# A change to a kernel

A Trainium2 kernel in raw Bass. Each change is traced through the code before it is run; then its result is given, and at the end why.

## The inputs

From the reference program:

~~~python
D_MODEL = 1024
BATCH = 1
SEQ = 512
DEPTH = 2
GRID_W = 64
CTX_LEN = 256
N_MIXERS = 4
EPS = 1e-6
ROPE_BASE = 10000.0
FOURIER_GROUPS = 8
DIFF_HEADS = 8
DIFF_HEAD_DIM = 64
DIFF_Q_BLOCK = 128
SSD_D_INNER = 2 * D_MODEL
SSD_HEAD_DIM = 64
SSD_HEADS = SSD_D_INNER // SSD_HEAD_DIM
SSD_STATE = 128
SSD_GROUPS = 8
SSD_CONV = 5
SSD_CONV_DIM = SSD_D_INNER + 2 * SSD_GROUPS * SSD_STATE
SSD_IN_DIM = SSD_D_INNER + SSD_CONV_DIM + 2 * SSD_HEADS
HGRN_HEAD_DIM = 128
HGRN_HEADS = D_MODEL // HGRN_HEAD_DIM
SCAN_CHUNK = 64
PEER_HEADS = 8
PEER_N_KEYS = 128
PEER_EXPERTS = PEER_N_KEYS ** 2
PEER_KEY_DIM = 256
PEER_TOPK = 16
PEER_BLOCK = 128
kernel_name = "hybrid_prefix_dit_fnet_diffattn_ssd_hgrn2_peer"
_drawn_inputs = setup_inputs
def setup_inputs(seed: int = 0) -> dict:
    key = jax.random.key(seed)
    ks = iter(jax.random.split(key, 40))
    D = D_MODEL
    def nrm(shape, scale):
        return jax.random.normal(next(ks), shape, jnp.float32) * scale
    def n_of(kind):
        return len(range(kind, DEPTH, N_MIXERS))
    nA, nB, nC, nD = n_of(0), n_of(1), n_of(2), n_of(3)
    dt0 = jnp.exp(jax.random.uniform(next(ks), (nC, 2, SSD_HEADS), jnp.float32,
                                     math.log(1e-3), math.log(1e-1)))
    return {
        "x": nrm((BATCH, SEQ, D), 1.0),
        "c": nrm((BATCH, D), 1.0),
        "ctx": nrm((BATCH, CTX_LEN, D), 1.0),
        "c_ctx": nrm((D,), 1.0),
        "w_mod": nrm((DEPTH, D, 6 * D), 0.5 * D ** -0.5),
        "b_mod": nrm((DEPTH, 6 * D), 0.02),
        "norm_g": 1.0 + nrm((DEPTH, 2, D), 0.02),
        "four_w_out": nrm((nA, D, D), D ** -0.5),
        "diff_w_in": nrm((nB, D, 3 * D), D ** -0.5),
        "diff_lam": nrm((nB, 4, DIFF_HEAD_DIM), 0.1),
        "diff_norm_g": 1.0 + nrm((nB, 2 * DIFF_HEAD_DIM), 0.02),
        "diff_w_out": nrm((nB, D, D), D ** -0.5),
        "ssd_w_in": nrm((nC, D, SSD_IN_DIM), D ** -0.5),
        "ssd_conv_w": nrm((nC, SSD_CONV, SSD_CONV_DIM), SSD_CONV ** -0.5),
        "ssd_conv_b": nrm((nC, SSD_CONV_DIM), 0.02),
        "ssd_a_log": jnp.log(jax.random.uniform(next(ks), (nC, 2, SSD_HEADS), jnp.float32, 1.0, 16.0)),
        "ssd_dt_bias": dt0 + jnp.log(-jnp.expm1(-dt0)),
        "ssd_d": 1.0 + nrm((nC, SSD_HEADS), 0.1),
        "ssd_norm_g": 1.0 + nrm((nC, SSD_D_INNER), 0.02),
        "ssd_w_out": nrm((nC, SSD_D_INNER, D), SSD_D_INNER ** -0.5),
        "hgrn_w_in": nrm((nD, D, 5 * D), D ** -0.5),
        "hgrn_lb": nrm((DEPTH, D), 0.1),
        "hgrn_norm_g": 1.0 + nrm((nD, D), 0.02),
        "hgrn_w_out": nrm((nD, D, D), D ** -0.5),
        "peer_wq": nrm((DEPTH, D, PEER_HEADS * PEER_KEY_DIM), D ** -0.5),
        "peer_keys": nrm((DEPTH, PEER_HEADS, 2, PEER_N_KEYS, PEER_KEY_DIM // 2), (PEER_KEY_DIM // 2) ** -0.5),
        "peer_u": nrm((DEPTH, PEER_EXPERTS, D), D ** -0.5),
        "peer_v": nrm((DEPTH, PEER_EXPERTS, D), 0.25),
        "final_g": 1.0 + nrm((D,), 0.02),
    }
def setup_inputs(seed=0):
    import zlib
    import numpy as np
    out = dict(_drawn_inputs(seed))
    spreads = {}
    factors = {'norm_g': 5.468, 'diff_lam': 2.69, 'diff_norm_g': 24.586, 'final_g': 7.412}
    for name, (base, spread) in spreads.items():
        noise = np.random.default_rng([zlib.crc32(name.encode()), seed]).standard_normal(out[name].shape)
        drawn = base * np.exp(spread * noise) if base else spread * noise
        out[name] = __import__('jax').numpy.asarray(drawn.astype(out[name].dtype))
    for name, factor in factors.items():
        out[name] = (out[name] * factor).astype(out[name].dtype)
    return out
~~~

## The kernel

This version passes the check below. Parts that the changes do not touch are left out, as marked.

~~~python
import concourse.bass as bass
from concourse import mybir
P = 128
D = 1024
KD = D // P
SEQ, CTX = 512, 256
LT, CT = SEQ // P, CTX // P
NT = LT + CT
GRID_W = 64
GROUPS = 8
HEADS, HEAD_DIM = 8, 64
ROPE_BASE = 10000.0
PEER_HEADS = 8
# ... lines 14 to 23 left out
X_AT = 0
MOD2_AT = 6144
MOD1_AT = 12288
# ... lines 27 to 31 left out
IDENT_AT = 30824
NORM_G_AT = 30952
ROW_AT = 33000
BIAS_AT = 34536
# ... lines 36 to 38 left out
AB_AT = 48872
DFT_C_AT = 51944
HT_AT = 18432
V_AT = 24576
KT_AT = 30952
QT_AT = 37096
WIN_AT = 41192
ROPE_AT = 49384
ROT_AT = 49896
PROB_AT = 18432
# ... lines 49 to 54 stand in the diff
HNEXT_AT = 13312
PHT_AT = 14336
DIAG_AT = 15360
QT1_AT = 16384
CAND_AT = 16640
IDX_AT = 17152
PIDENT_AT = 17664
SMALL_AT = 17792
KEYS_AT = 18152
WQ_AT = 20200
# ... lines 65 to 67 left out
def build(nc, x, cc, w_mod, b_mod, norm_g, four_w, diff_w_in, diff_lam, diff_g, diff_w_out, peer_wq,
          keys_t, experts, final_g, dft_l, dft_c, dft_g, rope, ident, iota, out):
    F32, BF16, U32 = mybir.dt.float32, mybir.dt.bfloat16, mybir.dt.uint32
    ALU, ACT, AX = mybir.AluOpType, mybir.ActivationFunctionType, mybir.AxisListType
    ds = bass.ds
    A = nc.alloc_sbuf_tensor("arena", [P, ARENA], F32)
    PS = nc.alloc_psum_tensor("ps", [P, 8 * 512], F32)
    def at(off, *shape):
        n = 1
        for s in shape:
            n *= s
        v = A[:, off:off + n]
        if len(shape) == 2:
            v = v.rearrange("p (a b) -> p a b", b=shape[1])
        if len(shape) == 3:
            v = v.rearrange("p (a b c) -> p a b c", b=shape[1], c=shape[2])
        return v
    def bank(b, n=512):
        return PS[:, b * 512:b * 512 + n]
    X = at(X_AT, NT, D)
    ident_sb = at(IDENT_AT, P)
# ... lines 89 to 93 left out
    lam = pers[:, 48:56]
    eps = pers[:, 56:57]
# ... lines 96 to 98 left out
    ossq = pers[:, 88:96]
    orstd = pers[:, 96:104]
    sems = {}
    def sem(name):
        if name not in sems:
            sems[name] = nc.alloc_semaphore(name)
        return sems[name]
    def wait(eng, name, value):
        if not (isinstance(value, int) and value <= 0):
            eng.wait_ge(sem(name), value)
    sel = at(SEL_AT, 2 * P)[0:2, :]
    def modulation(i):
        n = f"m{i}_"
        wm = w_mod[i].rearrange("(k p) n -> p k n", p=P)
        bias = at(BIAS_AT, 6 * D)
        gains = at(NORM_G_AT, 2, D)
        NB = 3
        with nc.Block() as block:
            @block.sync
            def _(sp):
                if i == 0:
                    sp.dma_start(c_in, cc).then_inc(sem("c_in"), 16)
                sp.dma_start(sel, ident_rows).then_inc(sem(n + "tables"), 16)
                sp.dma_start(ident_sb, ident).then_inc(sem(n + "tables"), 16)
                sp.dma_start(bias[0:2, :], b_mod[i:i + 1, :].to_broadcast([2, 6 * D])).then_inc(sem(n + "bias"), 16)
                sp.dma_start(gains, norm_g[i:i + 1, :, :].to_broadcast([P, 2, D])).then_inc(sem(n + "gains"), 16)
                for ch in range(12):
                    wait(sp, n + "product", ch - NB + 1)
                    sp.dma_start(at(WMOD_AT + 4096 * (ch % NB), KD, 512), wm[:, :, ch * 512:(ch + 1) * 512]
                                 ).then_inc(sem(n + f"w{ch % NB}"), 16)
                    if i == 0 and ch == 3:
                        sp.dma_start(X, x.rearrange("(t p) d -> p t d", p=P)).then_inc(sem("x_in"), 16)
                    if i == 0 and ch == 5:
                        sp.dma_start(at(DFT_L_AT, 4096), dft_l).then_inc(sem("dft_in"), 16)
                        sp.dma_start(at(DFT_G_AT, 256), dft_g).then_inc(sem("dft_in"), 16)
            @block.tensor
            def _(pe):
                pe.wait_ge(sem("silu"), 1)
                pe.wait_ge(sem(n + "tables"), 32)
                def spread_rows(ch):
                    pe.wait_ge(sem(n + "row"), ch + 1)
                    wait(pe, n + "spread_out", ch - 1)
                    for s in range(2):
                        last = nc.tensor.matmul(bank(2 + 2 * (ch % 2) + s), sel[:, s * P:(s + 1) * P],
                                                at(ROW_AT + 512 * (ch % NB), 512)[0:2, :], start=True, stop=True)
                    last.then_inc(sem(n + "spread"), 1)
                for ch in range(12):
                    pe.wait_ge(sem(n + f"w{ch % NB}"), 16 * (ch // NB + 1))
                    wait(pe, n + "row", ch - 1)
                    w = at(WMOD_AT + 4096 * (ch % NB), KD, 512)
                    for k in range(KD):
                        last = nc.tensor.matmul(bank(ch % 2)[0:2, :], silu_c[:, k, :], w[:, k, :],
                                                start=(k == 0), stop=(k == KD - 1))
# ... lines 152 to 156 left out
            def _(dve):
                dve.wait_ge(sem(n + "bias"), 16)
                for ch in range(12):
                    dve.wait_ge(sem(n + "product"), ch + 1)
                    wait(dve, n + "spread", ch - NB + 1)
                    nc.vector.tensor_tensor(at(ROW_AT + 512 * (ch % NB), 512)[0:2, :], bank(ch % 2)[0:2, :],
                                            bias[0:2, ch * 512:(ch + 1) * 512], ALU.add
                                            ).then_inc(sem(n + "row"), 1)
            @block.scalar
            def _(act):
# ... lines 167 to 170 left out
                for ch in range(12):
                    kind, half = ch // 2, ch % 2
                    base = (MOD1_AT if kind < 3 else MOD2_AT) + (kind % 3) * 2 * D
# ... lines 174 to 189 left out
    def mod_row(base, kind, stream):
        return at(base + kind * 2 * D + stream * D, D)
# ... lines 192 to 197 left out
    def fourier_layer():
# ... lines 199 to 205 left out
        def chan_out(act, g):
            act.wait_ge(sem("f_chan"), g + 1)
            nc.scalar.copy(YT[:, g, 0:SEQ], bank(3))
            nc.scalar.copy(YT[:, g, SEQ:], bank(4, 256)).then_inc(sem("f_chan_out"), 1)
        with nc.Block() as block:
            @block.sync
            def _(sp):
                sp.dma_start(at(DFT_C_AT, 1024), dft_c).then_inc(sem("dftc_in"), 16)
                sp.dma_start(wout, four_w.rearrange("(k p) n -> p k n", p=P)).then_inc(sem("wout_in"), 16)
            @block.scalar
            def _(act):
                act.wait_ge(sem("x_in"), 16)
                act.wait_ge(sem("eps"), 1)
                square_sums(NT, at(TMP_AT - 2048, D), "f_rms")
                for g in range(GROUPS):
                    act.wait_ge(sem("f_token"), g + 1)
                    wait(act, "f_chan", g - 1)
                    ab = at(AB_AT + 1536 * (g % 2), 2, 768)
                    nc.scalar.copy(ab[:, 1, 0:SEQ], bank(1))
                    nc.scalar.copy(ab[:, 1, SEQ:], bank(7, 256)).then_inc(sem("f_sin"), 1)
# ... lines 226 to 229 left out
            def _(dve):
                nc.vector.memset(eps, EPS).then_inc(sem("eps"), 1)
# ... lines 232 to 241 left out
                for g in range(GROUPS):
                    dve.wait_ge(sem("f_token"), g + 1)
                    wait(dve, "f_chan", g - 1)
                    ab = at(AB_AT + 1536 * (g % 2), 2, 768)
                    nc.vector.tensor_copy(ab[:, 0, 0:SEQ], bank(0))
                    nc.vector.tensor_copy(ab[:, 0, SEQ:], bank(2, 256)).then_inc(sem("f_cos"), 1)
                for t in range(NT):
                    dve.wait_ge(sem("f_out"), t + 1)
                    nc.vector.tensor_tensor(res, PS[:, 512 * (5 if t % 2 else 0):][:, 0:D],
                                            mod_row(MOD1_AT, 2, t // LT), ALU.mult).then_inc(sem("f_out_read"), 1)
# ... lines 252 to 255 left out
            def _(pe):
                def token_transform(g):
                    wait(pe, "f_cos", g)
                    wait(pe, "f_sin", g)
# ... lines 260 to 269 left out
                def channel_transform(g):
                    pe.wait_ge(sem("f_cos"), g + 1)
                    pe.wait_ge(sem("f_sin"), g + 1)
                    wait(pe, "f_chan_out", g)
# ... lines 274 to 289 left out
                for t in range(NT):
                    wait(pe, "f_out_read", t - 1)
                    b = 5 if t % 2 else 0
                    for half in range(2):
                        for k in range(KD):
                            last = nc.tensor.matmul(bank(b + half), YT[:, k, t * P:(t + 1) * P],
                                                    wout[:, k, half * 512:(half + 1) * 512],
                                                    start=(k == 0), stop=(k == KD - 1))
                    last.then_inc(sem("f_out"), 1)
    def attention_layer():
        HT = at(HT_AT, NT, KD, P)
        V = at(V_AT, NT, D)
        KT = at(KT_AT, HEADS, SEQ + CTX)
        QT = at(QT_AT, HEADS, SEQ)
        htmp = at(V_AT, 2, D)
        rope_sb = at(ROPE_AT, LT, 2, 64)
        w_in = diff_w_in.rearrange("(k p) n -> p k n", p=P)
        QCH = [(0, LT), (1, LT), (2, NT), (3, NT), (4, NT), (5, NT)]
        STEPS = [(c, t) for c, n in QCH for t in range(n)]
        with nc.Block() as block:
            @block.sync
            def _(sp):
                sp.dma_start(at(ROPE_AT, LT * 128), rope_t).then_inc(sem("rope_in"), 16)
                for c in range(2):
                    sp.dma_start(at(WIN_AT + 4096 * c, KD, 512), w_in[:, :, c * 512:(c + 1) * 512]
                                 ).then_inc(sem(f"win{c}"), 16)
            @block.scalar
            def _(act):
                square_sums(NT, at(TMP_AT, D), "a_rms")
                for t in range(NT):
                    act.wait_ge(sem("a_tr"), t + 1)
                    nc.scalar.copy(at(HT_AT + t * D, D), PS[:, (t % 2) * D:(t % 2 + 1) * D]
                                   ).then_inc(sem("a_tr_out"), 1)
            @block.vector
            def _(dve):
# ... lines 325 to 327 left out
                for t in range(NT):
                    s = t // LT
                    wait(dve, "a_tr", t - 1)
                    nc.vector.scalar_tensor_tensor(out=htmp[:, t % 2, :], in0=X[:, t, :], scalar=rstd[:, t:t + 1],
                                                   in1=mod_row(MOD1_AT, 1, s), op0=ALU.mult, op1=ALU.mult)
                    dve.drain()
                    nc.vector.tensor_tensor(htmp[:, t % 2, :], htmp[:, t % 2, :], mod_row(MOD1_AT, 0, s), ALU.add
                                            ).then_inc(sem("a_norm"), 1)
            @block.tensor
            def _(pe):
                for t in range(NT):
                    pe.wait_ge(sem("a_norm"), t + 1)
                    wait(pe, "a_tr_out", t - 1)
                    for k in range(KD):
                        last = nc.tensor.transpose(PS[:, (t % 2) * D + k * P:(t % 2) * D + (k + 1) * P],
                                                   htmp[:, t % 2, k * P:(k + 1) * P], ident_sb)
                    last.then_inc(sem("a_tr"), 1)
        with nc.Block() as block:
            @block.sync
            def _(sp):
                done = 0
                for c, n in QCH:
                    if c >= 2:
                        sp.wait_ge(sem("p_mm"), done)
                        sp.dma_start(at(WIN_AT + 4096 * (c % 2), KD, 512), w_in[:, :, c * 512:(c + 1) * 512]
# ... lines 353 to 357 left out
            def _(pe):
                def turn(i):
                    j = i
                    pe.wait_ge(sem("p_rot"), j + 1)
                    wait(pe, "p_turn_out", j - 1)
                    for q in range(4):
                        last = nc.tensor.transpose(bank(2 + j % 2)[:, q * P:(q + 1) * P],
                                                   at(ROT_AT + 512 * (j % 2), 512)[:, q * P:(q + 1) * P], ident_sb)
                    last.then_inc(sem("p_turn"), 1)
                for i, (c, t) in enumerate(STEPS):
                    pe.wait_ge(sem(f"win{c % 2}"), 16 * (c // 2 + 1))
                    wait(pe, "p_read", i - 1)
                    w = at(WIN_AT + 4096 * (c % 2), KD, 512)
                    for k in range(KD):
                        last = nc.tensor.matmul(bank(i % 2), HT[:, t, k, :], w[:, k, :],
                                                start=(k == 0), stop=(k == KD - 1))
                    last.then_inc(sem("p_mm"), 1)
                    if i >= 1 and STEPS[i - 1][0] < 4:
                        turn(i - 1)
            @block.vector
            def _(dve):
                dve.wait_ge(sem("rope_in"), 16)
                for i, (c, t) in enumerate(STEPS):
                    dve.wait_ge(sem("p_mm"), i + 1)
                    src = bank(i % 2)
                    if c >= 4:
                        nc.vector.tensor_copy(V[:, t, (c - 4) * 512:(c - 3) * 512], src).then_inc(sem("p_read"), 1)
                        continue
                    wait(dve, "p_turn", i - 1)
                    rot = at(ROT_AT + 512 * (i % 2), 512)
                    if t >= LT:
# ... lines 389 to 391 left out
                    cos = rope_sb[:, t, 0:1, :].to_broadcast([P, 8, 64])
                    nc.vector.tensor_tensor(rot.rearrange("p (h d) -> p h d", d=64),
                                            src.rearrange("p (h d) -> p h d", d=64), cos, ALU.mult)
                    tmp = at(TMP_AT, 512)
                    t4 = tmp.rearrange("p (h a b f) -> p h a b f", a=2, b=2, f=16)
                    s4 = src.rearrange("p (h a b f) -> p h a b f", a=2, b=2, f=16)
                    sin = rope_sb[:, t, 1, :].rearrange("p (a b f) -> p a b f", a=2, b=2)
                    for a in range(2):
                        for b in range(2):
                            sb_ = sin[:, a, b, :].unsqueeze(1).to_broadcast([P, 8, 16])
                            last = nc.vector.tensor_tensor(t4[:, :, a, b, :], s4[:, :, a, 1 - b, :], sb_, ALU.mult)
                    last.then_inc(sem("p_read"), 1)
                    dve.drain()
                    nc.vector.tensor_tensor(rot, rot, tmp, ALU.add).then_inc(sem("p_rot"), 1)
                    dve.drain()
            @block.scalar
            def _(act):
                for i, (c, t) in enumerate(STEPS):
                    if c >= 4:
                        break
                    act.wait_ge(sem("p_turn"), i + 1)
                    dst, h0 = (QT, 4 * c) if c < 2 else (KT, 4 * (c - 2))
                    nc.scalar.copy(dst[:, h0:h0 + 4, t * P:(t + 1) * P],
                                   bank(2 + i % 2).rearrange("p (q n) -> p q n", n=P)).then_inc(sem("p_turn_out"), 1)
# ... lines 416 to 429 stand in the diff
                sp.dma_start(lam_in, diff_lam.to_broadcast([P, 256])).then_inc(sem("lam_in"), 16)
                sp.dma_start(subg, diff_g.to_broadcast([P, P])).then_inc(sem("lam_in"), 16)
                sp.dma_start(wo, diff_w_out.rearrange("(k p) n -> p k n", p=P)).then_inc(sem("wo_in"), 16)
            @block.tensor
# ... lines 434 to 508 stand in the diff
                for j in range(2):
                    nc.vector.tensor_tensor_reduce(out=tmp[:, 0:64], in0=lam_in[:, 128 * j:128 * j + 64],
                                                   in1=lam_in[:, 128 * j + 64:128 * j + 128], scale=1.0, scalar=0.0,
                                                   op0=ALU.mult, op1=ALU.add, accum_out=lam[:, j:j + 1])
                    dve.drain()
                nc.vector.tensor_scalar(subg, subg, 1.0 - LAM_INIT, None, ALU.mult).then_inc(sem("t_lam_sum"), 1)
                dve.wait_ge(sem("t_lam_exp"), 1)
                nc.vector.tensor_tensor(lam[:, 4:5], lam[:, 2:3], lam[:, 3:4], ALU.subtract)
                dve.drain()
                nc.vector.tensor_scalar(lam[:, 5:6], lam[:, 4:5], LAM_INIT, None, ALU.add)
                dve.drain()
# ... lines 520 to 526 stand in the diff
                    pr, z, r = prob(i), zsum[:, 2 * (i % 2):2 * (i % 2) + 2], rz_at[:, 2 * (i % 2):2 * (i % 2) + 2]
                    dve.wait_ge(sem("t_exp"), i + 1)
                    wait(dve, "t_turn", i - 1)
                    nc.vector.reciprocal(r, z)
                    dve.drain()
                    nc.vector.tensor_scalar(pr[:, 1, :], pr[:, 1, :], r[:, 1:2], lam[:, 5:6], ALU.mult, ALU.mult)
                    dve.drain()
                    nc.vector.scalar_tensor_tensor(out=pr[:, 2, :], in0=pr[:, 0, :], scalar=r[:, 0:1], in1=pr[:, 1, :],
                                                   op0=ALU.mult, op1=ALU.subtract).then_inc(sem("t_diff"), 1)
                def head_out(i):
# ... lines 537 to 574 stand in the diff
        W = lambda eng, name, value: wait(eng, n_ + name, value)
        def wait_apart(eng, name, value):
            W(eng, name, value)
            if not isinstance(value, int):
                eng.sem_inc(S(name + "_seen"), 1)
        hcur, hnext = at(HCUR_AT, D), at(HNEXT_AT, D)
        hT = at(PHT_AT, KD, P)
        diag = at(DIAG_AT, SLOTS, P)
        q_sb, qT = at(CAND_AT, 256), at(QT1_AT, 2, P)
        cand, masked = at(CAND_AT, 256), at(CAND_AT + 256, 256)
        grid2 = at(CAND_AT, 512)
        pid = at(PIDENT_AT, P)
        keys = at(KEYS_AT, 2 * PEER_HEADS * N_KEYS)
        wq = at(WQ_AT, KD * 2048)
# ... lines 589 to 601 left out
        gate_next = small[:, 244:260]
        gate = small[:, 260:276]
        idx_f = small[:, 276:292]
        idx2 = at(IDX_AT, 2 * TOPK).bitcast(U32)
        dots = small[:, 308:324]
        act_out = small[:, 324:340]
        iota_sb = small[:, 340:356]
        r1 = small[:, 356:357]
        s1 = small[:, 357:358]
        zero = small[:, 358:359]
# ... lines 612 to 617 stand in the diff
            last.then_inc(S("q"), 1)
        def q_turn(pe, r):
            W(pe, "q_out", r + 1)
            for c in range(2):
                last = nc.tensor.transpose(qT_ps[:, c * P:(c + 1) * P], q_sb[:, c * P:(c + 1) * P], pid)
            last.then_inc(S("qT"), 1)
        def key_product(pe, r, head):
            W(pe, "qT_out", r + 1)
            for c in range(2):
                last = nc.tensor.matmul(s_ps[:, c * P:(c + 1) * P], qT[:, c, :],
                                        keys[:, ds(head * 256 + c * P, P)], start=True, stop=True)
            last.then_inc(S("scores"), 1)
        def copy_q(act, r):
            W(act, "q", r + 1)
            W(act, "idx", r)
            nc.scalar.copy(q_sb, q_ps).then_inc(S("q_out"), 1)
        def copy_qT(act, r):
            W(act, "qT", r + 1)
            W(act, "scores", r)
            nc.scalar.copy(at(QT1_AT, 256), qT_ps).then_inc(S("qT_out"), 1)
        def gate_exp(act, r):
            W(act, "best", r + 1)
            nc.scalar.activation(expo, shifted, ACT.Exp, accum_out=total)
            act.drain().then_inc(S("expo"), 1)
        def top_keys(dve, r):
            wait_apart(dve, "scores", r + 1)
# ... lines 644 to 653 left out
        def top_pairs(dve, r):
            nc.vector.tensor_tensor(cand.rearrange("p (a b) -> p a b", b=TOPK),
                                    top[:, 0:16].unsqueeze(2).to_broadcast([P, TOPK, TOPK]),
                                    top[:, 16:32].unsqueeze(1).to_broadcast([P, TOPK, TOPK]), ALU.add)
# ... lines 658 to 667 left out
            nc.vector.tensor_scalar(shifted, best, best[:, 0:1], None, ALU.subtract).then_inc(S("best"), 1)
            dve.drain()
        def expert_numbers(dve, r):
# ... lines 671 to 677 left out
            nc.vector.tensor_tensor(g3, rank.unsqueeze(2).to_broadcast([P, 32, TOPK]),
                                    iota_sb.unsqueeze(1).to_broadcast([P, 32, TOPK]), ALU.is_equal)
            dve.drain()
            for c in range(2):
                nc.vector.tensor_tensor(g3[:, 16 * c:16 * c + 16, :], g3[:, 16 * c:16 * c + 16, :],
                                        top_f[:, 16 * c:16 * c + 16].unsqueeze(1).to_broadcast([P, TOPK, TOPK]),
                                        ALU.mult)
            dve.drain()
            nc.vector.reduce_sum(part, g3, AX.X)
            dve.drain()
            W(dve, "idx_taken", r)
            nc.vector.scalar_tensor_tensor(out=idx_f, in0=part[:, 0:16], scalar=float(N_KEYS), in1=part[:, 16:32],
                                           op0=ALU.mult, op1=ALU.add).then_inc(S("idx"), 1)
        def gates(dve, r):
            W(dve, "expo", r + 1)
            nc.vector.reciprocal(rtotal, total)
            dve.drain()
            nc.vector.tensor_scalar(gate_next, expo, rtotal, None, ALU.mult)
        def pe_unit(pe, u, next_head, route, first=None):
            if route:
                if first is not None:
                    turn_h(pe, first)
                    W(pe, "hT_out", first + 1)
                q_product(pe, u + 1, next_head)
            for b in range(BATCHES):
                W(pe, "diag", u * BATCHES + b + 1)
                for j in range(BATCH):
                    s = (b * BATCH + j) % SLOTS
                    for half in range(2):
                        last = nc.tensor.matmul(acc[:, half * 512:(half + 1) * 512], diag[:, s, :],
                                                ring[:, s, D + half * 512:D + (half + 1) * 512],
                                                start=False, stop=False, skip_group_check=True)
                last.then_inc(S("slots_free"), 1)
# ... lines 711 to 714 left out
        def act_unit(act, u, route, first=None):
            if route and first is not None:
                copy_h(act, first)
            for b in range(BATCHES):
                W(act, "dots", u * BATCHES + b + 1)
                nc.scalar.activation(act_out[:, b * BATCH:(b + 1) * BATCH], dots[:, b * BATCH:(b + 1) * BATCH],
                                     ACT.Gelu).then_inc(S("gelu"), 1)
# ... lines 722 to 727 left out
        def dve_unit(dve, u, route):
            def diagonals(b):
                W(dve, "gelu", u * BATCHES + b + 1)
                for j in range(b * BATCH, (b + 1) * BATCH):
                    last = nc.vector.tensor_scalar(diag[:, j % SLOTS, :], pid, act_out[:, j:j + 1], gate[:, j:j + 1],
                                                   ALU.mult, ALU.mult)
                last.then_inc(S("diag"), 1)
            dve.drain()
            nc.vector.tensor_copy(gate, gate_next)
            dve.drain()
            for b in range(BATCHES):
                for j in range(b * BATCH, (b + 1) * BATCH):
                    W(dve, f"landed{j % SLOTS}", u * 32 + 16 * (j // SLOTS + 1))
                    last = nc.vector.tensor_tensor_reduce(out=ring[:, j % SLOTS, 0:D], in0=ring[:, j % SLOTS, 0:D], in1=hcur, scale=1.0,
                                                          scalar=0.0, op0=ALU.mult, op1=ALU.add,
                                                          accum_out=dots[:, j:j + 1])
                last.then_inc(S("dots"), 1)
                if b >= 1:
                    diagonals(b - 1)
                if route and b == 3:
                    top_keys(dve, u + 1)
                    top_pairs(dve, u + 1)
                if route and b == 4:
                    expert_numbers(dve, u + 1)
                if route and b == 5:
                    gates(dve, u + 1)
            diagonals(BATCHES - 1)
        def pool_unit(pool, u, parity):
            idx = idx2[:, parity * TOPK:(parity + 1) * TOPK]
            wait_apart(pool, "idx", u + 1)
            nc.gpsimd.tensor_scalar_add(idx, idx_f, float(layer * EXPERTS)).then_inc(S("idx_taken"), 1)
            wait_apart(pool, "idx_taken", u + 1)
            for b in range(BATCHES):
                wait_apart(pool, "slots_free", u * BATCHES + b + 1)
                for j in range(b * BATCH, (b + 1) * BATCH):
                    nc.gpsimd.indirect_dma_start(out=ring[:, j % SLOTS, :], out_offset=None, in_=experts,
                                                 in_offset=bass.IndirectOffsetOnAxis(ap=idx[:, j:j + 1], axis=0)
                                                 ).then_inc(S(f"landed{j % SLOTS}"), 16)
        def x_tile(t):
            return A[:, ds(t * D + X_AT, D)]
# ... lines 768 to 774 stand in the diff
        def norm_dve(dve, t):
            W(dve, "rms", t + 1)
            nc.vector.reciprocal(r1, r1)
            dve.drain()
            nc.vector.scalar_tensor_tensor(out=hnext, in0=x_tile(t), scalar=r1, in1=mod_of(t, 1),
                                           op0=ALU.mult, op1=ALU.mult)
            dve.drain()
            nc.vector.tensor_tensor(hnext, hnext, mod_of(t, 0), ALU.add).then_inc(S("hnext"), 1)
        def turn_h(pe, t):
            W(pe, "hnext", t + 1)
            for k in range(KD):
                last = nc.tensor.transpose(hT_ps[:, k * P:(k + 1) * P], hnext[:, k * P:(k + 1) * P], pid)
            last.then_inc(S("hT"), 1)
        def copy_h(act, t):
            W(act, "hT", t + 1)
# ... lines 790 to 796 stand in the diff
            for half in range(2):
                mm = nc.tensor.matmul(acc[:, half * 512:(half + 1) * 512], pid, zero.to_broadcast([P, 512]),
                                      start=not last, stop=last, skip_group_check=True)
            return mm
        def pe_tile(pe, t, route):
            clear_acc(pe, t)
            with pe.Fori(0, PEER_HEADS - 1) as h:
                pe_unit(pe, t * PEER_HEADS + h, h + 1, True)
            pe_unit(pe, t * PEER_HEADS + PEER_HEADS - 1, 0, route, first=t + 1)
            clear_acc(pe, t, last=True).then_inc(S("acc"), 1)
        def act_tile(act, t, route):
            if route:
                norm_act(act, t + 1)
            with act.Fori(0, PEER_HEADS - 1) as h:
# ... lines 811 to 836 stand in the diff
                with pool.Fori(0, tiles) as t:
                    with pool.Fori(0, PEER_HEADS, 2) as h:
                        pool_unit(pool, t * PEER_HEADS + h, 0)
                        pool_unit(pool, t * PEER_HEADS + h + 1, 1)
            @block.tensor
            def _(pe):
# ... lines 843 to 849 stand in the diff
                key_product(pe, 0, 0)
                if tiles > 1:
                    with pe.Fori(0, tiles - 1) as t:
                        pe_tile(pe, t, True)
                pe_tile(pe, tiles - 1, False)
            @block.scalar
            def _(act):
                norm_act(act, 0)
                copy_h(act, 0)
                copy_q(act, 0)
                copy_qT(act, 0)
                gate_exp(act, 0)
                with act.Fori(0, tiles - 1) as t:
                    act_tile(act, t, True)
                act_tile(act, tiles - 1, False)
            @block.vector
            def _(dve):
                nc.vector.memset(zero, 0.0)
# ... lines 868 to 874 stand in the diff
                gates(dve, 0)
                with dve.Fori(0, tiles - 1) as t:
                    dve_tile(dve, t, True)
                dve_tile(dve, tiles - 1, False)
    def last_norm():
        g = at(H_AT, D)
        y = at(H_AT + D, LT, D)
        with nc.Block() as block:
            @block.sync
            def _(sp):
                sp.dma_start(g, final_g.to_broadcast([P, D])).then_inc(sem("final_g_in"), 16)
                for t in range(LT):
                    sp.wait_ge(sem("l_done"), t + 1)
                    sp.dma_start(out[t * P:(t + 1) * P, :], y[:, t, :]).then_inc(sem("stored"), 16)
                sp.wait_ge(sem("stored"), 16 * LT)
            @block.scalar
            def _(act):
                square_sums(LT, at(TMP_AT - D, D), "l_rms")
            @block.vector
            def _(dve):
                dve.wait_ge(sem("final_g_in"), 16)
                dve.wait_ge(sem("l_rms"), 1)
                nc.vector.reciprocal(rstd[:, 0:LT], rstd[:, 0:LT])
                dve.drain()
                for t in range(LT):
                    nc.vector.scalar_tensor_tensor(out=y[:, t, :], in0=X[:, t, :], scalar=rstd[:, t:t + 1], in1=g,
                                                   op0=ALU.mult, op1=ALU.mult).then_inc(sem("l_done"), 1)
# ... lines 902 to 906 left out
    peer(1, LT)
    last_norm()
def kernel(**inputs):
# ... lines 910 to 924 left out
    row = (pos // GRID_W).astype(np.float32)[:, None] * freqs
# ... lines 926 to 928 left out
    rope = np.stack([cos, sin], 1).reshape(LT, P, 128).transpose(1, 0, 2).reshape(P, -1).astype(np.float32)
    sel = np.zeros((2, 2, P), np.float32)
    sel[0, 0] = sel[1, 1] = 1.0
    arrays = {
        "x": np.concatenate([g["x"][0], g["ctx"][0]], 0),
        "cc": np.stack([g["c"][0], g["c_ctx"]], 1).reshape(KD, P, 2).transpose(1, 0, 2).reshape(P, 2 * KD),
        "w_mod": g["w_mod"], "b_mod": g["b_mod"], "norm_g": g["norm_g"], "four_w": g["four_w_out"][0],
        "diff_w_in": g["diff_w_in"][0], "diff_lam": g["diff_lam"].reshape(1, -1), "diff_g": g["diff_norm_g"],
        "diff_w_out": g["diff_w_out"][0], "peer_wq": g["peer_wq"],
# ... lines 938 to 948 left out
    build(nc, t["x"], t["cc"], t["w_mod"], t["b_mod"], t["norm_g"], t["four_w"], t["diff_w_in"], t["diff_lam"],
          t["diff_g"], t["diff_w_out"], t["peer_wq"], t["keys_t"], t["experts"], t["final_g"], t["dft_l"], t["dft_c"],
# ... lines 951 to 953 left out
~~~

## The check

Each version is built for the chip and then run in the instruction-level simulator with its race detector on. The run must end, and the outputs must be finite and agree with the reference within bounds. A version can fail by a data race, a semaphore race, a deadlock, NaN or inf, wrong values, a read of memory that it has not written, or a refusal by the build. The simulator fills memory that was never written with NaN and refuses most reads of bytes that still belong to an earlier tile.

## Change 1, to the kernel above

~~~diff
--- before.py
+++ after.py
@@ -49,6 +49,7 @@
 WO_AT = 41192
 SUBG_AT = 49384
 O_AT = 49896
+O2_AT = 12288
 OT_AT = 50920
 TMP_AT = 51944
 HCUR_AT = 12288
@@ -416,14 +417,19 @@
         scale = float(HEAD_DIM) ** -0.5
         K = SEQ + CTX
         wo = at(WO_AT, KD, D)
-        O = at(O_AT, HEADS, P)
         OT = at(OT_AT, KD, P)
         tmp = at(TMP_AT, D)
         subg = at(SUBG_AT, P)
         lam_in = at(SUBG_AT + P, 256)
         UNITS = [(m, h) for m in range(LT) for h in range(HEADS)]
+        turn_ps = PS[:, 6 * 512:6 * 512 + K]
+        o_ps = PS[:, 6 * 512 + K:6 * 512 + K + P]
         def prob(i):
             return at(PROB_AT + 4 * K * (i % 2), 4, K)
+        def score_ps(i):
+            return PS[:, 3 * 512 * (i % 2):3 * 512 * (i % 2 + 1)]
+        def O(m):
+            return at(O_AT if m % 2 == 0 else O2_AT, HEADS, P)
         with nc.Block() as block:
             @block.sync
             def _(sp):
@@ -434,75 +440,87 @@
             def _(pe):
                 def scores(i):
                     m, h = UNITS[i]
-                    wait(pe, "t_exp", i)
+                    wait(pe, "t_exp", i - 1)
                     for c in range(2):
                         q = QT[64 * c:64 * c + 64, h, m * P:(m + 1) * P]
-                        for lo, hi in ((0, 512), (512, K)):
-                            last = nc.tensor.matmul(PS[:, c * D + lo:c * D + hi], q,
+                        cuts = (0, 512, K) if c == 0 else (0, 1024 - K, K)
+                        for lo, hi in zip(cuts, cuts[1:]):
+                            last = nc.tensor.matmul(score_ps(i)[:, c * K + lo:c * K + hi], q,
                                                     KT[64 * c:64 * c + 64, h, lo:hi], start=True, stop=True)
                     last.then_inc(sem("t_scores"), 1)
-                def values(i):
-                    m, h = UNITS[i]
-                    a, aT = prob(i)[:, 2, :], prob(i)[:, 3, :]
+                def turn(i):
                     pe.wait_ge(sem("t_diff"), i + 1)
-                    wait(pe, "t_turn_out", i)
+                    wait(pe, "t_o_out", i)
                     for k in range(NT):
-                        last = nc.tensor.transpose(PS[:, 4 * 512 + k * P:4 * 512 + (k + 1) * P],
-                                                   a[:, k * P:(k + 1) * P], ident_sb)
+                        last = nc.tensor.transpose(turn_ps[:, k * P:(k + 1) * P],
+                                                   prob(i)[:, 2, k * P:(k + 1) * P], ident_sb)
                     last.then_inc(sem("t_turn"), 1)
                 def mix(i):
                     m, h = UNITS[i]
                     aT = prob(i)[:, 3, :]
                     pe.wait_ge(sem("t_turn_out"), i + 1)
-                    wait(pe, "t_o_out", i)
                     for k in range(NT):
-                        last = nc.tensor.matmul(bank(6, P), aT[:, k * P:(k + 1) * P], V[:, k, h * P:(h + 1) * P],
+                        last = nc.tensor.matmul(o_ps, aT[:, k * P:(k + 1) * P], V[:, k, h * P:(h + 1) * P],
                                                 start=(k == 0), stop=(k == NT - 1))
                     last.then_inc(sem("t_o"), 1)
                 def project(m):
                     pe.wait_ge(sem("t_onorm"), m + 1)
+                    pe.wait_ge(sem("t_o_out"), HEADS * (m + 1) + (2 if m < LT - 1 else 0))
                     for half in range(2):
-                        wait(pe, "t_oT_out", 2 * m + half)
                         for k in range(4):
-                            last = nc.tensor.transpose(bank(7)[:, k * P:(k + 1) * P], O[:, 4 * half + k, :], ident_sb)
-                        last.then_inc(sem("t_oT"), 1)
-                    pe.wait_ge(sem("t_oT_out"), 2 * m + 2)
+                            last = nc.tensor.transpose(bank(6 + half)[:, k * P:(k + 1) * P], O(m)[:, 4 * half + k, :],
+                                                       ident_sb)
+                    last.then_inc(sem("t_oT"), 1)
+                    pe.wait_ge(sem("t_oT_out"), m + 1)
                     for half in range(2):
-                        wait(pe, "t_y_out", 2 * m + half)
                         for k in range(KD):
-                            last = nc.tensor.matmul(bank(7), OT[:, k, :], wo[:, k, half * 512:(half + 1) * 512],
+                            last = nc.tensor.matmul(bank(6 + half), OT[:, k, :], wo[:, k, half * 512:(half + 1) * 512],
                                                     start=(k == 0), stop=(k == KD - 1))
-                        last.then_inc(sem("t_y"), 1)
+                    last.then_inc(sem("t_y"), 1)
+                    pe.wait_ge(sem("t_y_out"), m + 1)
                 scores(0)
+                scores(1)
                 pe.wait_ge(sem("wo_in"), 16)
                 for i, (m, h) in enumerate(UNITS):
-                    if i + 1 < len(UNITS):
-                        scores(i + 1)
-                    values(i)
+                    turn(i)
+                    if i + 2 < len(UNITS):
+                        scores(i + 2)
                     mix(i)
-                    if h == HEADS - 1:
-                        project(m)
+                    if h == 1 and m > 0:
+                        project(m - 1)
+                project(LT - 1)
             @block.scalar
             def _(act):
-                act.wait_ge(sem("t_lam_sum"), 1)
-                nc.scalar.activation(lam[:, 2:4], lam[:, 0:2], ACT.Exp).then_inc(sem("t_lam_exp"), 1)
-                for i, (m, h) in enumerate(UNITS):
+                def exponentials(i):
                     act.wait_ge(sem("t_max"), i + 1)
                     wait(act, "t_diff", i - 1)
                     for c in range(2):
-                        last = nc.scalar.activation(prob(i)[:, c, :], PS[:, c * D:c * D + K], ACT.Exp, scale=scale,
+                        last = nc.scalar.activation(prob(i)[:, c, :], score_ps(i)[:, c * K:(c + 1) * K], ACT.Exp,
+                                                    scale=scale,
                                                     bias=neg_max[:, 2 * (i % 2) + c:2 * (i % 2) + c + 1],
                                                     accum_out=zsum[:, 2 * (i % 2) + c:2 * (i % 2) + c + 1])
                     act.drain().then_inc(sem("t_exp"), 1)
+                def tile_turn(m):
+                    act.wait_ge(sem("t_oT"), m + 1)
+                    nc.scalar.copy(at(OT_AT, D), PS[:, 6 * 512:8 * 512]).then_inc(sem("t_oT_out"), 1)
+                def tile_rms(m):
+                    act.wait_ge(sem("t_ossq"), m + 1)
+                    nc.scalar.activation(orstd, ossq, ACT.Sqrt, scale=1.0 / P, bias=eps).then_inc(sem("t_orms"), 1)
+                act.wait_ge(sem("t_lam_sum"), 1)
+                nc.scalar.activation(lam[:, 2:4], lam[:, 0:2], ACT.Exp).then_inc(sem("t_lam_exp"), 1)
+                exponentials(0)
+                for i, (m, h) in enumerate(UNITS):
+                    if i + 1 < len(UNITS):
+                        exponentials(i + 1)
                     act.wait_ge(sem("t_turn"), i + 1)
-                    nc.scalar.copy(prob(i)[:, 3, :], PS[:, 4 * 512:4 * 512 + K]).then_inc(sem("t_turn_out"), 1)
-                    if h == HEADS - 1:
-                        act.wait_ge(sem("t_ossq"), m + 1)
-                        nc.scalar.activation(orstd, ossq, ACT.Sqrt, scale=1.0 / P, bias=eps
-                                             ).then_inc(sem("t_orms"), 1)
-                        for half in range(2):
-                            act.wait_ge(sem("t_oT"), 2 * m + half + 1)
-                            nc.scalar.copy(at(OT_AT + 512 * half, 512), bank(7)).then_inc(sem("t_oT_out"), 1)
+                    wait(act, "t_o", i - 1)
+                    nc.scalar.copy(prob(i)[:, 3, :], turn_ps).then_inc(sem("t_turn_out"), 1)
+                    if h == 0 and m > 0:
+                        tile_rms(m - 1)
+                    if h == 1 and m > 0:
+                        tile_turn(m - 1)
+                tile_rms(LT - 1)
+                tile_turn(LT - 1)
             @block.vector
             def _(dve):
                 dve.wait_ge(sem("lam_in"), 32)
@@ -520,7 +538,7 @@
                 def maxima(i):
                     dve.wait_ge(sem("t_scores"), i + 1)
                     nm = neg_max[:, 2 * (i % 2):2 * (i % 2) + 2]
-                    nc.vector.reduce_max(nm, PS[:, 0:2 * D].rearrange("p (c n) -> p c n", c=2)[:, :, 0:K], AX.X)
+                    nc.vector.reduce_max(nm, score_ps(i).rearrange("p (c n) -> p c n", c=2), AX.X)
                     dve.drain()
                     nc.vector.tensor_scalar(nm, nm, -scale, None, ALU.mult).then_inc(sem("t_max"), 1)
                 def difference(i):
@@ -537,38 +555,43 @@
                     m, h = UNITS[i]
                     dve.wait_ge(sem("t_o"), i + 1)
                     if h == 0:
-                        wait(dve, "t_oT", 2 * m)
-                    nc.vector.tensor_copy(O[:, h, :], bank(6, P)).then_inc(sem("t_o_out"), 1)
+                        wait(dve, "t_oT", m - 1)
+                    nc.vector.tensor_copy(O(m)[:, h, :], o_ps).then_inc(sem("t_o_out"), 1)
                 def tile_norm(m):
+                    o = O(m)
                     dve.drain()
                     sq = tmp.rearrange("p (h n) -> p h n", n=P)
-                    nc.vector.tensor_tensor(sq, O, O, ALU.mult)
+                    nc.vector.tensor_tensor(sq, o, o, ALU.mult)
                     dve.drain()
                     nc.vector.reduce_sum(ossq, sq, AX.X).then_inc(sem("t_ossq"), 1)
+                    nc.vector.tensor_tensor(o, o, subg.unsqueeze(1).to_broadcast([P, HEADS, P]), ALU.mult)
                     dve.wait_ge(sem("t_orms"), m + 1)
+                    dve.drain()
                     nc.vector.reciprocal(orstd, orstd)
                     dve.drain()
-                    nc.vector.tensor_tensor(O, O, orstd.unsqueeze(2).to_broadcast([P, HEADS, P]), ALU.mult)
-                    dve.drain()
-                    nc.vector.tensor_tensor(O, O, subg.unsqueeze(1).to_broadcast([P, HEADS, P]), ALU.mult
+                    nc.vector.tensor_tensor(o, o, orstd.unsqueeze(2).to_broadcast([P, HEADS, P]), ALU.mult
                                             ).then_inc(sem("t_onorm"), 1)
                 def tile_out(m):
-                    for half in range(2):
-                        dve.wait_ge(sem("t_y"), 2 * m + half + 1)
-                        lo, hi = 512 * half, 512 * (half + 1)
-                        nc.vector.tensor_tensor(tmp[:, lo:hi], bank(7), mod_row(MOD1_AT, 2, 0)[:, lo:hi], ALU.mult
-                                                ).then_inc(sem("t_y_out"), 1)
-                        dve.drain()
-                        nc.vector.tensor_tensor(X[:, m, lo:hi], X[:, m, lo:hi], tmp[:, lo:hi], ALU.add)
+                    dve.wait_ge(sem("t_y"), m + 1)
+                    nc.vector.tensor_tensor(tmp, PS[:, 6 * 512:8 * 512], mod_row(MOD1_AT, 2, 0), ALU.mult
+                                            ).then_inc(sem("t_y_out"), 1)
+                    dve.drain()
+                    nc.vector.tensor_tensor(X[:, m, :], X[:, m, :], tmp, ALU.add)
+                    dve.drain()
                 maxima(0)
                 for i, (m, h) in enumerate(UNITS):
-                    difference(i)
                     if i + 1 < len(UNITS):
                         maxima(i + 1)
-                    head_out(i)
-                    if h == HEADS - 1:
-                        tile_norm(m)
-                        tile_out(m)
+                    difference(i)
+                    if i >= 1:
+                        head_out(i - 1)
+                    if h == 0 and m > 0:
+                        tile_norm(m - 1)
+                    if h == 2 and m > 0:
+                        tile_out(m - 1)
+                head_out(len(UNITS) - 1)
+                tile_norm(LT - 1)
+                tile_out(LT - 1)
     def peer(layer, tiles):
         n_ = f"e{layer}_"
         S = lambda name: sem(n_ + name)
@@ -612,6 +635,7 @@
         acc, q_ps, qT_ps, s_ps = PS[:, 0:D], bank(2, 256), bank(3, 256), bank(4, 256)
         hT_ps = PS[:, 5 * 512:5 * 512 + D]
         def q_product(pe, r, head):
+            W(pe, "wq", head * 16 + 16)
             for k in range(KD):
                 last = nc.tensor.matmul(q_ps, hT[:, k, :], wq[:, ds(head * 256 + k * 2048, 256)],
                                         start=(k == 0), stop=(k == KD - 1))
@@ -768,7 +792,7 @@
         def mod_of(t, kind):
             return A[:, ds((t // LT) * D + (MOD2_AT + kind * 2 * D), D)]
         def norm_act(act, t):
-            W(act, "hcur", t)
+            W(act, "x_out", t)
             nc.scalar.activation(hnext, x_tile(t), ACT.Square, accum_out=s1)
             act.drain()
             nc.scalar.activation(r1, s1, ACT.Sqrt, scale=1.0 / D, bias=eps).then_inc(S("rms"), 1)
@@ -790,7 +814,7 @@
             nc.scalar.copy(at(PHT_AT, D), hT_ps).then_inc(S("hT_out"), 1)
         def take_h(dve):
             dve.drain()
-            nc.vector.tensor_copy(hcur, hnext).then_inc(S("hcur"), 1)
+            return nc.vector.tensor_copy(hcur, hnext)
         def clear_acc(pe, t, last=False):
             if not last:
                 W(pe, "acc_free", t + 1)
@@ -811,26 +835,29 @@
                 act_unit(act, t * PEER_HEADS + h, True)
             act_unit(act, t * PEER_HEADS + PEER_HEADS - 1, route, first=t + 1)
         def dve_tile(dve, t, route):
+            with dve.Fori(0, PEER_HEADS - 1) as h:
+                dve_unit(dve, t * PEER_HEADS + h, True)
             if route:
                 norm_dve(dve, t + 1)
-            with dve.Fori(0, PEER_HEADS - 1) as h:
-                dve_unit(dve, t * PEER_HEADS + h, True)
             dve_unit(dve, t * PEER_HEADS + PEER_HEADS - 1, route)
-            dve.drain()
-            W(dve, "acc", t + 1)
-            nc.vector.tensor_tensor(hcur, acc, mod_of(t, 2), ALU.mult).then_inc(S("acc_free"), 1)
-            dve.drain()
-            nc.vector.tensor_tensor(x_tile(t), x_tile(t), hcur, ALU.add)
             if route:
                 take_h(dve)
+            dve.drain()
+            W(dve, "acc", t + 1)
+            nc.vector.tensor_tensor(hnext, acc, mod_of(t, 2), ALU.mult).then_inc(S("acc_free"), 1)
+            dve.drain()
+            nc.vector.tensor_tensor(x_tile(t), x_tile(t), hnext, ALU.add).then_inc(S("x_out"), 1)
         with nc.Block() as block:
             @block.sync
             def _(sp):
                 sp.dma_start(pid, ident).then_inc(S("tables"), 16)
                 sp.dma_start(iota_sb, iota).then_inc(S("tables"), 16)
                 sp.dma_start(keys, keys_t[layer]).then_inc(S("keys"), 16)
-                sp.dma_start(wq.rearrange("p (k n) -> p k n", k=KD), peer_wq[layer].rearrange("(k p) n -> p k n", p=P)
-                             ).then_inc(S("wq"), 16)
+                for h in range(PEER_HEADS):
+                    W(sp, "wq", 16 * h)
+                    sp.dma_start(wq.rearrange("p (k n) -> p k n", k=KD)[:, :, h * 256:(h + 1) * 256],
+                                 peer_wq[layer].rearrange("(k p) n -> p k n", p=P)[:, :, h * 256:(h + 1) * 256]
+                                 ).then_inc(S("wq"), 16)
             @block.gpsimd
             def _(pool):
                 pool.sem_inc(S("slots_free"), AHEAD)
@@ -843,7 +870,6 @@
                 W(pe, "tables", 32)
                 turn_h(pe, 0)
                 W(pe, "hT_out", 1)
-                W(pe, "wq", 16)
                 q_product(pe, 0, 0)
                 q_turn(pe, 0)
                 W(pe, "keys", 16)
@@ -868,7 +894,7 @@
                 W(dve, "tables", 32)
                 dve.drain().then_inc(S("acc_free"), 1)
                 norm_dve(dve, 0)
-                take_h(dve)
+                take_h(dve).then_inc(S("x_out"), 1)
                 top_keys(dve, 0)
                 top_pairs(dve, 0)
                 expert_numbers(dve, 0)
~~~

### Trace

1. The hunks in order:
   - `O2_AT = 12288` is a new arena offset.
   - In attention: `turn_ps` is PS 3072..3840, `o_ps` is 3840..3968, `score_ps(i)` is three banks by parity, and `O(m)` has two homes.
   - 5-space
   - ACT: `exponentials(i+1)` is early, with `tile_turn` and `tile_rms`.
   - DVE: `maxima(i+1)` precedes `difference(i)`, and `head_out`, `tile_norm` and `tile_out` are delayed.
   - Peer: `wq` is loaded per head with a wait in `q_product`, semaphore `x_out` replaces `hcur`, and `norm_dve` and `take_h` move.

2. O2 covers 12288..13312, which is also MOD1 kind 0, stream 0. Does anyone still need that row? `mod_row(MOD1_AT, 0, s)` is read in the first attention block. The third block reads only `mod_row(MOD1_AT, 2, 0)`, at 12288+4096 = 16384. HCUR takes 12288 only in the later peer block. The row is dead, and O2 is written by `head_out` before `tile_norm` reads it.

3. Score layout, K = 768. Slot 0, c=0: 0..512 is bank 0 and 512..768 is bank 1. For c=1, the cuts (0, 256, 768) give 768..1024 (bank 1) and 1024..1536 (bank 2). Slot 1 shifts by 1536, to banks 3 to 5. No matmul crosses a bank. The view with c=2 has stride 768, matching `c * K` in the Exp reads.

4. Bank 1 (and bank 4) now takes two `start=True` matmuls. Does the second clear lose the first? Per the Trainium skill's PSUM page, `first_mm` clears bits and not data, and neither matmul accumulates afterwards. That closes the value question. A second question stays open: c=0 uses rows 0..63 and c=1 rows 64..127, so two different row tiles write one bank back to back. That page says such writes can collide in hardware. Formerly `c * D` put them in banks 0-1 and 2-3. Both are on one queue, with MATMULs completing in program order, but row tiles run concurrently. Whether the simulator's detector models two PE writes this way is not shown. This is a residual risk.

5. Reuse of the score slots. `scores(i+2)` waits `t_exp >= i+1`, so exp(i) is done, and exp(i) waited on `t_max`. For i=0, `scores(2)` needs t_exp 1. `neg_max` slot (i+1)%2 is rewritten by `maxima(i+1)`, which needs `t_scores >= i+2`. `scores(i+1)` had waited `t_exp >= i`, so exp(i-1) has read it. `exponentials(i+1)` waits `t_diff >= i`, which frees `zsum` and prob planes 0 and 1 from `difference(i-1)`. Plane 2 is freed by `t_turn >= i-1`, plane 3 by ACT's `t_o >= i-1`.

6. Banks 6 and 7: `turn(i)` waits `t_o_out >= i`, so DVE has read o_ps of i-1 and ACT has copied the earlier turn. `mix(i)` waits `t_turn_out >= i+1`, so ACT has left bank 7 before the o accumulation starts and clears its bits. The six mix matmuls are contiguous, so no other start splits them. DVE reads o_ps after `t_o`, and, `project` apart, ACT's next read of bank 7 follows `turn(i+1)`, which follows that DVE read. No two engines share bank 7 unordered.

7. Deadlock in the first trips. PE: scores 0, 1, then turn(0) needs t_diff 1. DVE: maxima 0, 1, then difference(0) needs t_exp 1. ACT: exp 0, 1, then t_turn 1. After that, turn(0), scores(2), copy, mix(0). DVE i=1: maxima(2), difference(1), head_out(0) on t_o 1. turn(1) needs t_diff 2 and t_o_out 1, both reached.

8. The tile boundary, i=8 to 10. DVE i=8: maxima(9), difference(8), head_out(7), tile_norm(0), which waits t_orms 1. ACT i=8: exp(9), whose maxima came first; the copy for turn(8), which needed t_o_out 8; tile_rms(0) on t_ossq 1. PE i=9: mix(9), then project(0) needs t_onorm 1 and t_o_out 8+2 = 10. DVE i=10: maxima(11) needs scores(11), issued before mix(9). difference(10) needs exp(10)... t_exp 11, done in ACT i=9 before its copy. head_out(9) makes t_o_out 10. Project transposes, ACT's tile_turn at i=9 supplies t_oT_out 1, y is made, and DVE's `tile_out(0)` follows in that same trip i=10. PE then passes t_y_out 1. The last project needs t_o_out 32, given by head_out(31). No cycle appears.

9. In project, transposes fill banks 6 and 7 after unit 9's o was read. ACT reads 1024 columns, PE overwrites after t_oT_out, and DVE reads after t_y. PE's wait on t_y_out guards turn(10). `O(m)` reuse: head_out at h=0 waits `t_oT >= m-1`, so project(m-2) has read that home.

10. `tile_norm` scales o by subg before orstd. Is the in-place write safe against `sq`? A drain lies between. The subg write and the orstd reciprocal are also separated by the drain after `t_orms`. The product commutes up to rounding. tmp in `tile_out` is drained before and after the X add.

11. wq: SP waits `wq >= 16*h` before each DMA, so one DMA is in flight per semaphore and 16*head+16 proves heads 0..head landed. Head h+1 runs 1..7, giving 32..128; the last unit uses head 0 and value 16. Columns in flight are other heads' columns. The DMA guidance's warning about sharing a semaphore between in-flight DMAs is met by the serial waits. On PE, register-valued waits ahead of matmuls already occur (`diag`).

12. x_out: the initial `take_h` makes 1, and the end of tile t makes t+2. `norm_act(t+1)` waits t+1. For t=0 that is the initial copy of hnext, and ACT has passed hT 1, so PE's turn_h(0) read is done too. For t=1 it needs 2, the end of tile 0, after DVE's scratch use of hnext. For LT=4 the last routed value is 3, reached at the end of tile 1.

13. Could hnext be overwritten while still read? `norm_dve(t+1)` follows rms t+2, after ACT's Square. PE's turn_h(t+1) waits hnext t+2, and DVE's `acc * mod` into hnext waits `acc >= t+1`, incremented after that turn. `take_h` reads hnext before, with a drain between. hcur stays the old tile through the last unit, whose dots need it, and changes only afterwards. r1 is rewritten by ACT only after x_out, beyond norm_dve. PE's last unit waits on norm_dve, placed before DVE's last unit and dependent only on ACT's early norm, so no cycle forms.

14. Weighing. Semaphore counts, slots and lifetimes all close. The riskiest new access is the shared score bank, 1 or 4, written from two row tiles. Its values close because neither accumulates and their columns are disjoint, but a bank-conflict report from the detector remains possible. The forecast is a pass, with a data race as the main alternative.

Verdict before the run: it passes the check (chance of passing: 77 in 100).

### Result

The version failed with a data race.

~~~text
PsumBankConflict: PSUM bank conflict (core 0): PE WRITE(ps) and the earlier PE WRITE(ps) both use PSUM bank 1, partitions 0-31, and nothing orders them: the earlier instruction is PE instruction #3034 and engine PE is only synchronized with PE instructions through #3032. PSUM collision: two Tensor Engine matmuls from different row tiles (stationary operands at SBUF partitions 0 and 64, tiling mode 64x128) write the same PSUM bank quadrant (partitions 0-127 and 0-127) without ordering. The PE array runs different row tiles of one tiling mode concurrently; on trn2 this is NRT error 1004 (PSUM_COLLISION) at 4 or more fp32 columns per matmul and silently wrong sums at 1-2 columns.
Prior Instruction I-3512 :  PE Matmult out=[dt.float32@ps_set+512:[[4096, 128], [1, 256]]] in=[dt.float32@arena_set+31464:[[53200, 64], [1, 256]], dt.float32@arena_set+37096:[[53200, 64], [1, 128]]] start_tensor_calc=True stop_tensor_calc=True tile_size=(64, 128) tile_position=(0, 0) 
Current Instruction I-3513 :  PE Matmult out=[dt.float32@ps_set+768:[[4096, 128], [1, 256]]] in=[dt.float32@arena_set+3435752:[[53200, 64], [1, 256]], dt.float32@arena_set+3441896:[[53200, 64], [1, 128]]] start_tensor_calc=True stop_tensor_calc=True tile_size=(64, 128) tile_position=(64, 0) 
~~~

## Trying a fix

Step 4 found this. With K = 768, `c == 0` writes `ps_set+512` from row tile 0, then `c == 1` writes `ps_set+768` from row tile 64: both bank 1, unordered. Bank 4 has the same pair. A PE wait between the halves must order them.

~~~diff
--- before.py
+++ after.py
@@ -443,4 +443,5 @@
                     wait(pe, "t_exp", i - 1)
                     for c in range(2):
+                        wait(pe, "t_half", c * (i + 1))
                         q = QT[64 * c:64 * c + 64, h, m * P:(m + 1) * P]
                         cuts = (0, 512, K) if c == 0 else (0, 1024 - K, K)
@@ -448,5 +449,5 @@
                             last = nc.tensor.matmul(score_ps(i)[:, c * K + lo:c * K + hi], q,
                                                     KT[64 * c:64 * c + 64, h, lo:hi], start=True, stop=True)
-                    last.then_inc(sem("t_scores"), 1)
+                        last.then_inc(sem("t_scores" if c else "t_half"), 1)
                 def turn(i):
                     pe.wait_ge(sem("t_diff"), i + 1)
~~~

Each `scores(i)` adds one `t_half` on its last `c == 0` matmul, and `c == 1` waits for `i + 1`, so both shared banks are ordered. PE alone raises the count, before its own wait, so no deadlock or semaphore race follows. `t_scores` still rises once per unit. One semaphore is added. The main risk is a later fault, in the delayed projection or peer waits, that this first stop hid. Chance of passing: 88 in 100.

The patched version passed the check.

The run confirms that ordering the two halves clears the reported conflict and that no second fault hid behind it; the patched version was not run on a chip. The patch cures the fault: `c == 1` starts only after the last `c == 0` matmul, the one in the shared bank. It gives up the overlap of the two row tiles within a unit. Waiting just before the later shared-bank write, with the unshared one issued first, would also do.

## Why change 1 failed

The rule that decides is in the message and in the Trainium skill's PSUM page: different row tiles may not write one bank at the same time, and software must order them. One PE queue and disjoint columns do not supply that order. Before the change, `c * D` kept the halves in separate banks. A chip would be harmed: the page gives an error at four or more fp32 columns, and here there are 256.

The trace in hindsight. Step 4 found the exact pair but did not count it as a fault. It wrote that "two different row tiles write one bank back to back" and that "row tiles run concurrently", then called it "a residual risk" because "Whether the simulator's detector models two PE writes this way is not shown". The rule it had cited makes this a fault, and the printed loop has no wait between c=0 and c=1. That was enough to forecast a data race.

Step 14 kept the bank conflict as a possible report but still forecast a pass, on the ground that the values close "because neither accumulates and their columns are disjoint". Those two facts, like step 4's "That closes the value question", answer only the bit-clearing question and not the collision.

Step 6's sentence that no two engines share bank 7 unordered is true but covers only pairs of engines.

Step 12's count is right: the end of tile t makes t+2, so 3 is reached at the end of tile 1, which serves `norm_act(3)` at t=2.

To carry over. When a change repacks PSUM outputs of matmuls whose operands start at different partitions, compute each output's bank and 32-partition quadrants. Require that writes from different row tiles of one tiling mode to one bank and quadrant be ordered by completion, even on the one PE queue with disjoint columns.
